# A change to a kernel

A Trainium2 kernel in raw Bass. Each change is traced through the code before it is run; then its result is given, and at the end why.

## The inputs

From the reference program:

~~~python
D_MODEL = 2048
BATCH = 1
SEQ = 256
DEPTH = 2
CHUNK = 64
N_MIXERS = 3
NORM_EPS = 1e-6
NEG = -1e30
D_FF = -(-8 * D_MODEL // (3 * 256)) * 256
CONV_WIDTH = 31
MLA_HEADS = D_MODEL // 128
Q_LORA_RANK = 512
KV_LORA_RANK = 512
QK_NOPE_DIM = 128
QK_ROPE_DIM = 64
V_HEAD_DIM = 128
MLA_ROPE_THETA = 10000.0
Q_BLOCK = 128
SWA_HEAD_DIM = 64
SWA_HEADS = D_MODEL // SWA_HEAD_DIM
SWA_KV_HEADS = SWA_HEADS // 8
WINDOW = 128
WINDOW_CHUNKS = WINDOW // CHUNK
SWA_ROPE_THETA = 150000.0
N_CONV_LAYERS = len(range(0, DEPTH, N_MIXERS))
N_MLA_LAYERS = len(range(1, DEPTH, N_MIXERS))
N_SWA_LAYERS = len(range(2, DEPTH, N_MIXERS))
kernel_name = 'hybrid_chunk_causal_conv_mla_swa_encoder'
~~~

The reference program's inputs, by name, type and shape:

~~~text
x: float32 [1, 256, 2048]
positions: int32 [1, 256]
attn_norm_g: float32 [2, 2048]
ffn_norm_g: float32 [2, 2048]
final_norm_g: float32 [2048]
conv_w_pw1: float32 [1, 2048, 4096]
conv_b_pw1: float32 [1, 4096]
conv_w_dw: float32 [1, 31, 2048]
conv_b_dw: float32 [1, 2048]
conv_ln_g: float32 [1, 2048]
conv_ln_b: float32 [1, 2048]
conv_w_pw2: float32 [1, 2048, 2048]
conv_b_pw2: float32 [1, 2048]
mla_w_dq: float32 [1, 2048, 512]
mla_q_norm_g: float32 [1, 512]
mla_w_uq: float32 [1, 512, 3072]
mla_w_dkv: float32 [1, 2048, 576]
mla_kv_norm_g: float32 [1, 512]
mla_w_ukv: float32 [1, 512, 4096]
mla_w_o: float32 [1, 2048, 2048]
swa_w_qkv: float32 [0, 2048, 2560]
swa_b_qkv: float32 [0, 2560]
swa_sinks: float32 [0, 32]
swa_w_o: float32 [0, 2048, 2048]
swa_b_o: float32 [0, 2048]
ffn_w_gate: float32 [2, 2048, 5632]
ffn_w_up: float32 [2, 2048, 5632]
ffn_w_down: float32 [2, 5632, 2048]
~~~

## The kernel

This version passes the check below. Parts that the changes do not touch are left out, as marked.

~~~python
from contextlib import ExitStack
import numpy as np
import concourse.bass as bass
from concourse import mybir
from concourse.alu_op_type import AluOpType as ALU
F32 = mybir.dt.float32
F32R = mybir.dt.float32r
I32 = mybir.dt.int32
ACT = mybir.ActivationFunctionType
AX = mybir.AxisListType
P = 128
D = 2048
S = 256
TT = S // P
KT = D // P
DFF = 5632
CH = 512
GK = 4
KG = KT // GK
RING = 4
LANDED = 64
EPS = 1e-6
TAPS = 31
HALO = TAPS - 1
CC = D // CH
CM = CH // P
HALVES = 2 * CC
PE_TAPS_LAST = 14
DVE_STEPS = 2 * TAPS
HEADS = 16
NOPE = 128
ROPE = 64
VD = 128
LORA = 512
LT = LORA // P
QH = NOPE + ROPE
KVH = NOPE + VD
PAIRS = HEADS // 2
SM_SCALE = float(QH) ** -0.5
NEG = -1e30
FC = DFF // CH
G_PW1 = 0
G_PW2 = G_PW1 + 2 * CC * KG
G_FFN0 = G_PW2 + CC * KG
G_DQ = G_FFN0 + 3 * FC * KG
G_DKV = G_DQ + KG
G_KR = G_DKV + KG
G_ATT = G_KR + 1
G_WO = G_ATT + 2 * PAIRS
G_FFN1 = G_WO + CC * KG
R_ATTN, R_FFN, R_LNG, R_LNB, R_BDW, R_QN, R_KVN = 0, 32, 64, 80, 96, 112, 116
R_ALL = 120
PI_DIGITS = 314159265358979323846264338327950288419716939937510582097494
TWO_PI = 2 * PI_DIGITS / 10 ** 59
TURN_BITS = 12
TURN_PIECES = 5
# ... lines 57 to 63 left out
def encoder(nc, x, positions, attn_norm_g, ffn_norm_g, final_norm_g, conv_w_pw1, conv_b_pw1, conv_w_dw,
# ... lines 65 to 67 left out
    with ctx:
        def sb(name, shape, dt=F32):
            return ctx.enter_context(nc.sbuf_tensor(name, shape, dt))
        def sem(name):
            return ctx.enter_context(nc.semaphore(name))
        resid = sb("resid", [P, TT, D])
        ytmp = sb("ytmp", [P, TT, D])
        x_hi = sb("x_hi", [P, KT, S], F32R)
        with nc.sbuf_tensor("x_f", [P, KT, S], F32) as x_f:
            pass
        x_lo = sb("x_lo", [P, KT, S], F32R)
        raw = sb("raw", [P, RING, GK * CH])
        w_hi = sb("w_hi", [P, RING, GK * CH], F32R)
        with nc.sbuf_tensor("below_diag", [P, 2, GK * CH], F32):
            with nc.sbuf_tensor("diag_last", [P, 2, PE_TAPS_LAST, P], F32) as diag_last:
                pass
        w_lo = sb("w_lo", [P, RING, GK * CH], F32R)
        a_hi = sb("a_hi", [P, 2, LT, S], F32R)
        a_lo = sb("a_lo", [P, 2, LT, S], F32R)
        row_bc = sb("row_bc", [P, D])
        scratch = sb("scratch", [P, 3584])
        ident = sb("ident", [P, P])
        tap_col = sb("tap_col", [P, TAPS, KT])
        vec_col = sb("vec_col", [P, R_ALL])
# ... lines 92 to 107 left out
        ps = ctx.enter_context(nc.psum_tensor("ps", [P, 8, 512], F32))
# ... lines 109 to 111 left out
        ang, a_top, a_low, frac, turns, whole, pos_f, pos_i = [scratch[:, S * n:S * n + S] for n in range(8)]
        vbuf = scratch[:, 0:CM * (S + HALO)].rearrange("p (m s) -> p m s", m=CM)
        o = CM * (S + HALO)
        acc = scratch[:, o:o + CM * S].rearrange("p (m s) -> p m s", m=CM)
# ... lines 116 to 140 left out
        def hi32(ap):
            return ap.bitcast(F32)
# ... lines 143 to 146 left out
        final_g_in = sem("final_g_in")
        raw_in = [sem(f"raw_in{n}") for n in range(RING)]
        hi_done = sem("hi_done")
        lo_dve = sem("lo_dve")
        group_used = sem("group_used")
        consts = sem("consts")
        vec_t = sem("vec_t")
# ... lines 154 to 159 left out
        y_act = sem("y_act")
        y_dve = sem("y_dve")
        x_tr = sem("x_tr")
        xf_act = sem("xf_act")
        xf_dve = sem("xf_dve")
        xhi_done = sem("xhi_done")
        xlo_done = sem("xlo_done")
        glu_sig_done = sem("glu_sig_done")
        glu_done = sem("glu_done")
        conv_step = sem("conv_step")
        diag_done = sem("diag_done")
        row_done = sem("row_done")
        conv_tr = sem("conv_tr")
# ... lines 173 to 203 left out
        stored = sem("stored")
        def val(n0, i=None, per=0):
            return n0 if i is None else i * per + n0
        def wait_lo(eng, g, i=None, per=0):
            eng.wait_ge(lo_dve, val(g - G_PW2 + 1, i, per))
        def norm_counts(n):
            return KT * (n - 1)
        def small_inputs():
            def rows(v):
                return v.rearrange("(t p) -> t p", p=P)
            return [(vec_row[R_ATTN:R_ATTN + 32, :], attn_norm_g.rearrange("l (t p) -> (l t) p", p=P)),
                    (vec_row[R_FFN:R_FFN + 32, :], ffn_norm_g.rearrange("l (t p) -> (l t) p", p=P)),
                    (vec_row[R_LNG:R_LNG + KT, :], rows(conv_ln_g[0])), (vec_row[R_LNB:R_LNB + KT, :], rows(conv_ln_b[0])),
                    (vec_row[R_BDW:R_BDW + KT, :], rows(conv_b_dw[0])), (vec_row[R_QN:R_QN + LT, :], rows(mla_q_norm_g[0])),
                    (vec_row[R_KVN:R_KVN + LT, :], rows(mla_kv_norm_g[0])), (bias1_row, rows(conv_b_pw1[0])),
                    (tap_row, conv_w_dw[0].rearrange("w (t p) -> (w t) p", p=P).rearrange("(q r) p -> r q p", q=4)),
                    (freq[:, :], inv_freq)]
        block = ctx.enter_context(nc.Block())
        @block.sync
        def _(sp):
            def load(src, g, i=None, per=0, cols=CH, tiles=GK):
                slot = g % RING
                if g < G_PW2 + RING:
                    sp.wait_ge(group_used, g - RING + 1)
                else:
                    wait_lo(sp, g - RING, i, per)
                sp.dma_start(raw[:, slot, 0:tiles * cols].rearrange("p (k n) -> p k n", k=tiles),
                             src).then_inc(raw_in[slot], LANDED)
            def tile_rows(w, rows, cols):
                return w.rearrange("(k p) n -> p k n", p=P)[:, rows, cols]
            x_t = x[0].rearrange("(t p) d -> p t d", p=P)
            small = small_inputs()
            for t in range(TT):
                sp.dma_start(resid[:, t, :], x_t[:, t, :]).then_inc(x_in[t], 16)
            w1 = conv_w_pw1[0].rearrange("(k p) (h n) -> p k h n", p=P, h=2)
            def pw1_loads(s):
                for j in range(KG):
                    g = G_PW1 + KG * s + j
                    slot = g % RING
                    if g >= RING:
                        sp.wait_ge(group_used, g - RING + 1)
                    dst = raw[:, slot, :].rearrange("p (k h n) -> p k h n", k=GK, h=2)
                    for h in range(2):
                        if s == 0 and j == 1 and h == 0:
                            for n in range(len(small) // 2):
                                sp.dma_start(*small[n]).then_inc(small_in, 16)
                            sp.wait_ge(small_in, 16 * 10)
                        sp.dma_start(dst[:, :, h, :], w1[:, GK * j:GK * j + GK, h, CH // 2 * s:CH // 2 * (s + 1)]
                                     ).then_inc(raw_in[slot], LANDED // 2)
            for s in range(HALVES):
                pw1_loads(s)
            def square_loads(w, g0):
                for j in range(KG):
                    load(tile_rows(w, slice(GK * j, GK * j + GK), slice(0, CH)), g0 + j)
                with sp.Fori(0, CC - 1) as i:
                    for j in range(KG):
                        load(tile_rows(w, slice(GK * j, GK * j + GK), bass.ds(i * CH + CH, CH)), g0 + KG + j, i, KG)
            square_loads(conv_w_pw2[0], G_PW2)
            def ffn_loads(l, g0):
                wg, wu, wd = ffn_w_gate[l], ffn_w_up[l], ffn_w_down[l]
                def up(g, c, i=None, per=0):
                    base = 0 if i is None else i * CH
                    for n, w in ((0, wg), (1, wu)):
                        for j in range(KG):
                            load(tile_rows(w, slice(GK * j, GK * j + GK), bass.ds(base + CH * c, CH)),
                                 g + KG * n + j, i, per)
                def down(g, c, i=None, per=0):
                    base = 0 if i is None else i * CH
                    for n in range(CC):
                        load(wd[bass.ds(base + CH * c, CH), CH * n:CH * n + CH].rearrange("(k p) n -> p k n", p=P),
                             g + n, i, per)
                up(g0, 0)
                with sp.Fori(0, FC - 1) as i:
                    up(g0 + 2 * KG, 1, i, 3 * KG)
                    down(g0 + 4 * KG, 0, i, 3 * KG)
                down(g0 + 3 * KG * FC - KG, FC - 1)
# ... lines 280 to 310 left out
        def _(pool):
            pool.memset(ident[:, :], 0.0).then_inc(consts, 1)
            pool.wait_ge(consts, 1)
            pool.affine_select(out=ident[:, :], in_=ident[:, :], compare_op=ALU.not_equal, fill=1.0, base=0,
                               pattern=[[-1, P]], channel_multiplier=1).then_inc(consts, 1)
            pool.wait_ge(rstd_ready, RSTD[3])
            half = ROPE // 2
            eye = ident[:, :].rearrange("p (h r) -> p h r", h=2)
            swap2 = swap.rearrange("p (h r) -> p h r", h=2)
            pool.tensor_scalar(swap2[:, :, 0:half], eye[:, :, half:ROPE], -1.0, None, ALU.mult).then_inc(swaps, 1)
            pool.tensor_copy(swap2[:, :, half:ROPE], eye[:, :, 0:half]).then_inc(swaps, 1)
            pool.wait_ge(swaps, 2)
            for n in range(2):
                pool.tensor_copy(twice[:, ROPE * n:ROPE * n + ROPE], ident[0:ROPE, 0:ROPE]).then_inc(swaps, 1)
                pool.tensor_copy(swap_twice[:, ROPE * n:ROPE * n + ROPE], swap[0:ROPE, 0:ROPE]).then_inc(swaps, 1)
            pool.memset(mask, 0.0).then_inc(swaps, 1)
            pool.wait_ge(swaps, 7)
            pool.memset(mask[0:64, 64:128], NEG).then_inc(swaps, 1)
            pool.memset(mask[0:64, 320:384], NEG).then_inc(swaps, 1)
            pool.wait_ge(final_g_in, 16)
            for idx, (n, t) in enumerate(FINAL):
                pool.wait_ge(out_added, ADDED[5] + TT * CC * (FC - 1) + idx + 1)
                pool.tensor_tensor(ytmp[:, t, CH * n:CH * n + CH], resid[:, t, CH * n:CH * n + CH],
                                   row_bc[:, CH * n:CH * n + CH], ALU.mult).then_inc(scaled_g, 1)
        @block.scalar
        def _(act):
# ... lines 337 to 339 left out
            act.wait_ge(consts, 2)
            act.activation(esum[:, 0:1], ident[:, 0:1], ACT.Square).then_inc(warm, 1)
            act.wait_ge(warm, 1)
            def hi(g, i=None, per=0):
                slot = g % RING
                act.wait_ge(raw_in[slot], val(LANDED * (g // RING + 1), i, LANDED * per // RING))
                if g >= G_PW2 + RING:
                    act.wait_ge(group_used, val(g - RING + 1, i, per))
                act.activation(w_hi[:, slot, :], raw[:, slot, :], ACT.Copy).then_inc(hi_done, 1)
            def first_norm(gain):
                act.wait_ge(x_in[0], 16)
                act.activation(ytmp[:, 0, :], resid[:, 0, :], ACT.Square, accum_out=stat[:, 0:1]).then_inc(sq_act, 1)
                act.wait_ge(x_in[1], 16)
                act.activation(ytmp[:, 1, D // 2:], resid[:, 1, D // 2:], ACT.Square, accum_out=ssq[:, 1, 0:1]).then_inc(sq_act, 1)
                act.dma_start(row_bc[:, :], conv_b_pw2[0:1, :].to_broadcast([P, D])).then_inc(bias2_in, 16)
                act.wait_ge(rstd_ready, 1)
                for n in range(CC):
                    act.activation(ytmp[:, 0, CH * n:CH * n + CH], resid[:, 0, CH * n:CH * n + CH], ACT.Copy,
                                   scale=rstd[:, 0:1]).then_inc(y_act, 1)
                act.wait_ge(vec_done, 1)
                for b in range(0, KT // 2, 2):
                    act.wait_ge(x_tr, b + 1)
                    for k in (2 * b, 2 * b + 1):
                        act.activation(x_f[:, k, :], ps[:, b, S * (k % 2):S * (k % 2) + S], ACT.Copy,
                                       scale=vec_col[:, gain + k:gain + k + 1]).then_inc(xf_act, 1)
            def chunk_hi(norm, n, gain):
                for kk in range(GK):
                    k = GK * n + kk
                    if kk % 2 == 0:
                        act.wait_ge(x_tr, XT[norm] + k // 2 + 1)
                    act.activation(x_hi[:, k, :], ps[:, TBANK[norm][n] + kk // 2, S * (kk % 2):S * (kk % 2) + S],
                                   ACT.Copy, scale=vec_col[:, gain + k:gain + k + 1]).then_inc(xhi_done, 1)
            def norm(norm, gain, done=0):
                for n in range(done, CC):
                    chunk_hi(norm, n, gain)
                act.wait_ge(out_added, ADDED[norm])
                act.activation(ytmp[:, 0, :], resid[:, 0, :], ACT.Square, accum_out=stat[:, 0:1]).then_inc(sq_act, 1)
            first_norm(R_ATTN)
            act.wait_ge(vec_done, 3)
            for mm in range(2):
                for w in range(PE_TAPS_LAST):
                    act.activation(diag_last[:, mm, w, :], ident[:, :], ACT.Copy,
                                   scale=tap_col[:, w, KT - 2 + mm:KT - 1 + mm]).then_inc(diag_done, 1)
            def gate_sigmoid(s):
                u = s % 2
                act.wait_ge(group_used, G_PW1 + KG * s + KG)
                if s >= 2:
                    act.wait_ge(glu_done, 2 * (s - 1))
                for mm in range(2):
                    col = KT + 2 * s + mm
                    act.activation(glu_sig[:, 2 * u + mm, :], ps[:, 2 * u + 1, S * mm:S * mm + S], ACT.Sigmoid,
                                   bias=bias1_col[:, col:col + 1]).then_inc(glu_sig_done, 1)
            def rows_out(s):
                for t in range(TT):
                    act.wait_ge(conv_tr, TT * s + t + 1)
                    act.activation(ytmp[:, t, CH // 2 * s:CH // 2 * (s + 1)], ps[:, 4 + 2 * (s % 2) + t, 0:CH // 2],
                                   ACT.Copy).then_inc(row_done, 1)
            for s in range(HALVES - 1):
                gate_sigmoid(s)
                if s > 0:
                    rows_out(s - 1)
            hi(G_PW2)
            hi(G_PW2 + 1)
            gate_sigmoid(HALVES - 1)
            rows_out(HALVES - 2)
            hi(G_PW2 + 2)
            hi(G_PW2 + 3)
            rows_out(HALVES - 1)
            act.wait_ge(rstd_ready, 2)
            for c in range(CC):
                act.activation(ytmp[:, 0, CH * c:CH * c + CH], ytmp[:, 0, CH * c:CH * c + CH], ACT.Identity,
                               bias=shift[:, 0:1], scale=rstd[:, 0:1]).then_inc(y_act, 1)
            def gain_and_sigmoid(b):
                act.wait_ge(x_tr, XT[1] + b + 1)
# ... lines 414 to 429 left out
            def square(g0):
                for j in range(3):
                    hi(g0 + 4 + j)
                with act.Fori(0, CC - 1) as i:
                    for j in range(KG):
                        hi(g0 + 7 + j, i, KG)
# ... lines 436 to 440 left out
                def gate_sig(used, i=None):
                    for t in range(TT):
                        act.wait_ge(group_used, val(used, i, 12))
                        act.activation(ff_sig[:, t, :], ps[:, t, :], ACT.Sigmoid,
                                       scale=rstd[:, t:t + 1]).then_inc(ff_sig_done, 1)
                def hidden(c0, i=None):
                    for b in range(2):
                        act.wait_ge(ff_tr, val(2 * (FC * l + c0) + b + 1, i, 2))
                        act.activation(a_hi[:, 0, 2 * b:2 * b + 2, :].rearrange("p k s -> p (k s)"), ps[:, 4 + b, :],
                                       ACT.Copy).then_inc(ahi_done, 1)
# ... lines 451 to 484 left out
            def latent_hi(which, bank, gain):
                for k in range(LT):
                    if k % 2 == 0:
                        act.wait_ge(lat_tr, 2 * which + k // 2 + 1)
                    act.activation(a_hi[:, which, k, :], ps[:, bank + k // 2, S * (k % 2):S * (k % 2) + S], ACT.Copy,
                                   scale=vec_col[:, gain + k:gain + k + 1]).then_inc(ahi_done, 1)
# ... lines 491 to 555 left out
        def _(dve):
            links = [0]
            def link(ins):
                links[0] += 1
                ins.then_inc(chain, 1)
                dve.wait_ge(chain, links[0])
            def lo(g, i=None, per=0):
                dve.wait_ge(hi_done, val(g - G_PW2 + 1, i, per))
                dve.tensor_tensor(w_lo[:, g % RING, :], raw[:, g % RING, :], hi32(w_hi[:, g % RING, :]),
                                  ALU.subtract).then_inc(lo_dve, 1)
            def inv_sqrt(root=rstd, c=slice(0, TT)):
                link(dve.tensor_scalar(newton[:, c].bitcast(I32), stat[:, c].bitcast(I32), 1, None, ALU.logical_shift_right))
                link(dve.tensor_scalar(root[:, c].bitcast(I32), newton[:, c].bitcast(I32), -1.0, float(0x5F3759DF),
                                       ALU.mult, ALU.add))
                for step in range(3):
                    link(dve.scalar_tensor_tensor(newton[:, c], root[:, c], -0.5, root[:, c], ALU.mult, ALU.mult))
                    link(dve.tensor_tensor(newton[:, c], newton[:, c], stat[:, c], ALU.mult))
                    last = dve.scalar_tensor_tensor(root[:, c], newton[:, c], 1.5, root[:, c], ALU.add, ALU.mult)
                    if step < 2:
                        link(last)
                return last
            def mean_square(n, width):
                dve.wait_ge(sq_act, n)
                link(dve.tensor_scalar(stat[:, :], stat[:, :], 1.0 / width, EPS, ALU.mult, ALU.add))
            def chunk_lo(norm, n, gain):
                for kk in range(GK):
                    k = GK * n + kk
                    if kk % 2 == 0:
                        dve.wait_ge(xhi_done, norm_counts(norm) + k + 2)
                    dve.scalar_tensor_tensor(x_lo[:, k, :], ps[:, TBANK[norm][n] + kk // 2, S * (kk % 2):S * (kk % 2) + S],
                                             vec_col[:, gain + k:gain + k + 1], hi32(x_hi[:, k, :]),
                                             ALU.mult, ALU.subtract).then_inc(xlo_done, 1)
            def square_sum(norm):
                link(dve.tensor_tensor_reduce(out=ytmp[:, 1, :], in0=resid[:, 1, :], in1=resid[:, 1, :], scale=1.0,
                                              scalar=0.0, op0=ALU.mult, op1=ALU.add, accum_out=stat[:, 1:2]))
                mean_square(SQ[norm], D)
                inv_sqrt().then_inc(rstd_ready, 1)
            def first_norm(gain):
                link(dve.tensor_tensor_reduce(out=ytmp[:, 1, 0:D // 2], in0=resid[:, 1, 0:D // 2], in1=resid[:, 1, 0:D // 2],
                                              scale=1.0, scalar=0.0, op0=ALU.mult, op1=ALU.add, accum_out=stat[:, 1:2]))
                dve.wait_ge(sq_act, SQ[0])
                link(dve.tensor_tensor(stat[:, 1:2], stat[:, 1:2], ssq[:, 1, 0:1], ALU.add))
                mean_square(SQ[0], D)
                inv_sqrt().then_inc(rstd_ready, 1)
                dve.wait_ge(rstd_ready, RSTD[0])
                for n in range(CC):
                    dve.tensor_scalar(ytmp[:, 1, CH * n:CH * n + CH], resid[:, 1, CH * n:CH * n + CH], rstd[:, 1:2],
                                      None, ALU.mult).then_inc(y_dve, 1)
                dve.wait_ge(vec_t, 1)
                dve.tensor_copy(vec_col[:, :], ps[:, 6, 0:R_ALL]).then_inc(vec_done, 1)
                dve.tensor_copy(bias1_col[:, :], ps[:, 6, P:P + 2 * KT]).then_inc(vec_done, 1)
                dve.tensor_copy(tap_col[:, :, :].rearrange("p w t -> p (w t)"), ps[:, 7, 0:TAPS * KT]).then_inc(vec_done, 1)
                dve.wait_ge(vec_done, 3)
                for b in range(1, KT // 2, 2):
                    dve.wait_ge(x_tr, b + 1)
                    for k in (2 * b, 2 * b + 1):
                        dve.tensor_scalar(x_f[:, k, :], ps[:, b, S * (k % 2):S * (k % 2) + S],
                                          vec_col[:, gain + k:gain + k + 1], None, ALU.mult).then_inc(xf_dve, 1)
            def norm(norm, gain, done=0):
                for n in range(done, CC):
                    chunk_lo(norm, n, gain)
                dve.wait_ge(out_added, ADDED[norm])
                square_sum(norm)
# ... lines 619 to 623 left out
            for t in range(TT):
                dve.tensor_tensor(resid[:, t, :], resid[:, t, :], row_bc[:, :], ALU.add).then_inc(out_added, 1)
            dve.memset(vbuf[:, :, 0:HALO], 0.0).then_inc(conv_step, 1)
            def conv_half(s):
                u = s % 2
                w0 = 0 if s < HALVES - 1 else PE_TAPS_LAST
                dve.wait_ge(group_used, G_PW1 + KG * s + KG)
                for mm in range(2):
                    m, tile = 2 * u + mm, 2 * s + mm
                    dve.wait_ge(glu_sig_done, tile + 1)
                    dve.scalar_tensor_tensor(vbuf[:, m, HALO:], ps[:, 2 * u, S * mm:S * mm + S],
                                             bias1_col[:, tile:tile + 1], glu_sig[:, m, :],
                                             ALU.add, ALU.mult).then_inc(glu_done, 1)
                if s >= 2:
                    dve.wait_ge(conv_tr, TT * (s - 1))
                for w in range(w0, TAPS):
                    if s == HALVES - 2 and w == TAPS - 8:
                        lo(G_PW2)
                    for mm in range(2):
                        m, tile = 2 * u + mm, 2 * s + mm
                        if w == w0:
                            dve.wait_ge(glu_done, tile + 1)
                            dve.tensor_scalar(acc[:, m, :], vbuf[:, m, w:w + S], tap_col[:, w, tile:tile + 1],
                                              vec_col[:, R_BDW + tile:R_BDW + tile + 1],
                                              ALU.mult, ALU.add).then_inc(conv_step, 1)
                            continue
                        dve.wait_ge(conv_step, 1 + DVE_STEPS * s + 2 * (w - w0) + mm - 1)
                        dve.scalar_tensor_tensor(acc[:, m, :], vbuf[:, m, w:w + S], tap_col[:, w, tile:tile + 1],
                                                 acc[:, m, :], ALU.mult, ALU.add).then_inc(conv_step, 1)
                if s > 0:
                    row_stats(s - 1)
            def row_stats(s):
                for t in range(TT):
                    dve.wait_ge(row_done, TT * s + t + 1)
                    last = dve.bn_stats(bn[:, t, s, :], ytmp[:, t, CH // 2 * s:CH // 2 * (s + 1)])
                return last
# ... lines 660 to 670 left out
            def silu(b):
                dve.wait_ge(z_sig_done, b + 1)
                if b >= 2:
                    dve.wait_ge(xlo_done, norm_counts(1) + 2 * b - 2)
                dve.tensor_tensor(z_act[:, b % 2, :], z_buf[:, b % 2, :], z_sig[:, b % 2, :],
                                  ALU.mult).then_inc(z_act_done, 1)
            silu(0)
            for b in range(KT // 2):
# ... lines 679 to 681 left out
                dve.tensor_tensor(x_lo[:, 2 * b:2 * b + 2, :].rearrange("p k s -> p (k s)"), z_act[:, b % 2, :],
                                  hi32(x_hi[:, 2 * b:2 * b + 2, :]).rearrange("p k s -> p (k s)"),
                                  ALU.subtract).then_inc(xlo_done, 2)
                if b % 2 == 0 and b // 2 < KG - 1:
                    lo(G_PW2 + b // 2 + 1)
            def rope_angle():
                dve.wait_ge(xlo_done, norm_counts(1) + KT)
                dve.wait_ge(pos_in, 16)
                link(dve.tensor_copy(pos_f, pos_i.bitcast(I32)))
                link(dve.tensor_scalar(ang, pos_f, freq[:, 0:1], None, ALU.mult))
                link(dve.tensor_scalar(a_top.bitcast(I32), ang.bitcast(I32), -4096, None, ALU.bitwise_and))
                link(dve.tensor_tensor(a_low, ang, a_top, ALU.subtract))
                link(dve.memset(turns, 0.0))
            def rope_turns(n):
                piece = turn_pieces()[TURN_PIECES - 1 - n]
                for part in (a_low, a_top):
                    link(dve.tensor_scalar(whole.bitcast(I32), part, piece, None, ALU.mult))
                    link(dve.scalar_tensor_tensor(frac, part, piece, whole.bitcast(I32), ALU.mult, ALU.subtract))
                    link(dve.tensor_tensor(turns, turns, frac, ALU.add))
# ... lines 701 to 708 left out
            def add_block(g0, n):
                for t in range(TT):
                    dve.wait_ge(group_used, g0 + KG * n + KG)
                    cols = slice(CH * n, CH * n + CH)
                    dve.tensor_tensor(resid[:, t, cols], resid[:, t, cols], ps[:, TT * n + t, :],
                                      ALU.add).then_inc(out_added, 1)
# ... lines 715 to 737 left out
            def square(g0):
                def add(i=None):
                    for t in range(TT):
                        dve.wait_ge(group_used, val(g0 + KG if i is None else g0 + 2 * KG, i, KG))
                        if i is None:
                            cols, src = slice(0, CH), ps[:, t, :]
                        else:
                            cols = bass.ds(i * CH + CH, CH)
                            src = ps[:, bass.ds(i * TT + TT + t, 1), :].rearrange("p b n -> p (b n)")
                        dve.tensor_tensor(resid[:, t, cols], resid[:, t, cols], src, ALU.add).then_inc(out_added, 1)
                for j in range(3):
                    lo(g0 + 4 + j)
                add()
                with dve.Fori(0, CC - 1) as i:
                    for j in range(KG):
                        lo(g0 + 7 + j, i, KG)
                    add(i)
# ... lines 755 to 776 left out
                def gate_mul(c0, i=None):
                    for t in range(TT):
                        dve.wait_ge(ff_sig_done, val(2 * (FC * l + c0) + t + 1, i, 2))
                        dve.scalar_tensor_tensor(ff_h[:, t, :], ps[:, t, :], rstd[:, t:t + 1], ff_sig[:, t, :],
                                                 ALU.mult, ALU.mult).then_inc(ff_h_done, 1)
# ... lines 782 to 868 left out
            def pair_raw(g, h, i=None):
                dve.wait_ge(group_used, val(g + 1, i, 4))
                dve.tensor_copy(q_raw, ps[:, 1, 0:S]).then_inc(q_raw_done, 1)
                dve.wait_ge(q_raw_done, val(3 * h + 1, i, 6))
                dve.tensor_tensor(rope_a, q_raw, cosT[:, :], ALU.mult).then_inc(q_raw_done, 1)
            def pair_project(g, h, i=None):
                lo(g + 3, i, 4)
                pair_raw(g, h, i)
                lo(g + 4, i, 4)
                pair_queries(h, i)
# ... lines 879 to 885 left out
            def pair_keys(g, h, i=None):
                dve.wait_ge(group_used, val(g + 2, i, 4))
                dve.tensor_copy(v_sb.rearrange("p t f -> p (t f)"), ps[:, 3, :]).then_inc(v_done, 1)
            def pair_queries(h, i=None):
                dve.wait_ge(qr_swapped, val(h + 1, i, 2))
                dve.tensor_tensor(rope_b, ps[:, 1, S:2 * S], sinT[:, :], ALU.mult).then_inc(q_raw_done, 1)
                dve.wait_ge(q_raw_done, val(3 * h + 3, i, 6))
                dve.tensor_tensor(qrT, rope_a, rope_b, ALU.add).then_inc(qr_done, 1)
# ... lines 894 to 934 left out
        def _(pe):
            def w_rows(tensor, slot, cols=CH):
                return tensor[:, slot, 0:(GK * CH // cols) * cols].rearrange("p (k n) -> p k n", n=cols)
            def product(dst, pairs, first, last, skip=False):
                for n, (lhsT, rhs) in enumerate(pairs):
                    ins = pe.matmul(dst, lhsT, rhs, start=first and n == 0, stop=last and n == len(pairs) - 1,
                                    skip_group_check=skip)
                return ins
            def three(a_h, a_l, b_h, b_l):
                return [(a_h, b_h), (a_h, b_l), (a_l, b_h)]
# ... lines 945 to 957 left out
            def transposes(n, y_count):
                for b in range(KT // 2):
                    if n == 0 and b == 6:
                        pe.wait_ge(vec_done, 3)
                    if b % 2 == 0:
                        pe.wait_ge(y_act, y_count + b // 2 + 1)
                        pe.wait_ge(y_dve, y_count + b // 2 + 1)
                    for kk in range(2):
                        for t in range(TT):
                            ins = pe.transpose(ps[:, b, S * kk + P * t:S * kk + P * t + P],
                                               ytmp[:, t, P * (2 * b + kk):P * (2 * b + kk) + P], ident[:, :])
                    ins.then_inc(x_tr, 1)
# ... lines 970 to 987 left out
            def channel_half(s):
                u = s % 2
                for j in range(KG):
                    if j == 1 and s >= 2:
                        conv_rows(s - 2)
                    g = G_PW1 + KG * s + j
                    pe.wait_ge(raw_in[g % RING], LANDED * (g // RING + 1))
                    w = w_rows(raw, g % RING)
                    if s == 0:
                        pe.wait_ge(xf_act, GK // 2 * (j + 1))
                        pe.wait_ge(xf_dve, GK // 2 * (j + 1))
                    if s >= 2 and j == 0:
                        pe.wait_ge(glu_done, 2 * (s - 1))
                    for kk in range(GK):
                        k = GK * j + kk
                        for m in range(CM):
                            ins = product(ps[:, 2 * u + m // 2, S * (m % 2):S * (m % 2) + S],
                                          [(w[:, kk, P * m:P * m + P], x_f[:, k, :])],
                                          k == 0 and m % 2 == 0, k == KT - 1, skip=True)
                    ins.then_inc(group_used, 1)
            def conv_rows(s):
                u = s % 2
                pe.wait_ge(conv_step, 1 + DVE_STEPS * (s + 1))
                for t in range(TT):
                    for mm in range(2):
                        ins = pe.transpose(ps[:, 4 + 2 * u + t, P * mm:P * mm + P], acc[:, 2 * u + mm, P * t:P * t + P],
                                           ident[:, :])
                    ins.then_inc(conv_tr, 1)
            def conv_rows_last():
                s = HALVES - 1
                pe.wait_ge(diag_done, 2 * PE_TAPS_LAST)
                for mm in range(2):
                    pe.wait_ge(glu_done, 2 * s + mm + 1)
                    for w in range(PE_TAPS_LAST):
                        for t in range(TT):
                            product(ps[:, 6 + t, P * mm:P * mm + P],
                                    [(vbuf[:, 2 + mm, w + P * t:w + P * t + P], diag_last[:, mm, w, :])],
                                    mm == 0 and w == 0, False, skip=True)
                pe.wait_ge(conv_step, 1 + DVE_STEPS * s + 2 * (TAPS - PE_TAPS_LAST))
                for t in range(TT):
                    for mm in range(2):
                        ins = product(ps[:, 6 + t, P * mm:P * mm + P],
                                      [(acc[:, 2 + mm, P * t:P * t + P], ident[:, :])], False, True, skip=True)
                    ins.then_inc(conv_tr, 1)
            for s in range(HALVES):
                channel_half(s)
            conv_rows(HALVES - 2)
            conv_rows_last()
            pe.wait_ge(row_done, TT * HALVES)
            transposes(1, CC)
            def square(g0, x_count, between=None):
                for j in range(KG):
                    if between is not None and j == KG - 1:
                        between()
                    token_group(g0 + j, None, 0, j, [ps[:, t, :] for t in range(TT)], x_hi, x_lo, GK * j, KG,
                                x_count=x_count)
                with pe.Fori(0, CC - 1) as i:
                    dst = [ps[:, bass.ds(i * TT + TT + t, 1), :].rearrange("p b n -> p (b n)") for t in range(TT)]
                    for j in range(KG):
                        token_group(g0 + KG + j, i, KG, j, dst, x_hi, x_lo, GK * j, KG)
# ... lines 1048 to 1108 left out
                def between(n):
                    if n == 3:
                        pe.wait_ge(xlo_done, norm_counts(3) + GK)
                    if n >= 1:
                        residual_transposes(3, n - 1, ADDED[3] - TT * CC)
# ... lines 1114 to 1117 left out
            def chunks_to_ffn(norm, added):
                residual_transposes(norm, 0, added)
                residual_transposes(norm, 1, added)
                residual_transposes(norm, 2, added)
# ... lines 1122 to 1190 left out
                        def values(w):
                            return w[:, k, :].rearrange("p (a n) -> p a n", a=2)[:, :, NOPE:KVH]
# ... lines 1193 to 1211 left out
            def pair_queries(h, i=None):
                pe.wait_ge(q_raw_done, val(3 * h + 1, i, 6))
                pe.matmul(ps[:, 1, S:2 * S], swap, q_raw, start=True, stop=True).then_inc(qr_swapped, 1)
# ... lines 1215 to 1227 left out
            KEYS = (slice(0, P), slice(P, 2 * P), slice(2 * P, 3 * P))
# ... lines 1229 to 1244 left out
ADDED = {2: TT + TT * CC, 3: TT + TT * CC * (1 + FC), 5: TT + TT * CC * (2 + FC), 6: TT + TT * CC * (2 + 2 * FC)}
XT = {0: 0, 1: KT // 2, 2: KT, 3: 3 * KT // 2, 5: 2 * KT}
TBANK = {0: (0, 2, 4, 6), 2: (0, 2, 4, 6), 3: (2, 0, 2, 4), 5: (0, 2, 4, 6)}
RSTD = {0: 1, 2: 3, 3: 4, 5: 7, 6: 8}
SQ = {0: 2, 2: 3, 3: 4, 5: 7}
AHI = {0: 0, 1: 2 * FC + 2 * LT}
TILE_END = ((CC - 1, 0), (CC - 1, 1))
FINAL = [(0, 0), (0, 1), (1, 0), (1, 1), (2, 0), (3, 0), (2, 1), (3, 1)]
_INS = ['x', 'positions', 'attn_norm_g', 'ffn_norm_g', 'final_norm_g', 'conv_w_pw1', 'conv_b_pw1', 'conv_w_dw',
        'conv_b_dw', 'conv_ln_g', 'conv_ln_b', 'conv_w_pw2', 'conv_b_pw2', 'mla_w_dq', 'mla_q_norm_g', 'mla_w_uq',
        'mla_w_dkv', 'mla_kv_norm_g', 'mla_w_ukv', 'mla_w_o', 'ffn_w_gate', 'ffn_w_up', 'ffn_w_down']
def kernel(**inputs):
# ... lines 1257 to 1263 left out
    named.append(("inv_freq", np.tile(freqs, P // len(freqs)).reshape(P, 1)))
    for name, a in named:
        arrays[f"in_{name}_dram"] = a
        args.append(nc.dram_tensor(f"in_{name}_dram", a.shape, mybir.dt.from_np(a.dtype), kind="ExternalInput").ap())
    args.append(nc.dram_tensor("out_0_dram", (1, S, D), F32, kind="ExternalOutput").ap())
# ... lines 1269 to 1272 left out
~~~

## The check

Each version is built for the chip and then run in the instruction-level simulator with its race detector on. The run must end, and the outputs must be finite and agree with the reference within bounds. A version can fail by a data race, a semaphore race, a deadlock, NaN or inf, wrong values, a read of memory that it has not written, or a refusal by the build. The simulator fills memory that was never written with NaN and refuses most reads of bytes that still belong to an earlier tile.

## Change 1, to the kernel above

~~~diff
--- before.py
+++ after.py
@@ -25,8 +25,9 @@
 CC = D // CH
 CM = CH // P
 HALVES = 2 * CC
-PE_TAPS_LAST = 14
-DVE_STEPS = 2 * TAPS
+PE_TAPS = [2] * (HALVES - 1) + [14]
+DIAGS = 32
+CONV_STEPS = [1 + sum(2 * (TAPS - PE_TAPS[r]) for r in range(s)) for s in range(HALVES + 1)]
 HEADS = 16
 NOPE = 128
 ROPE = 64
@@ -42,6 +43,7 @@
 G_PW1 = 0
 G_PW2 = G_PW1 + 2 * CC * KG
 G_FFN0 = G_PW2 + CC * KG
+ACC0, ACC1 = G_PW1 + KG, G_PW2 + RING
 G_DQ = G_FFN0 + 3 * FC * KG
 G_DKV = G_DQ + KG
 G_KR = G_DKV + KG
@@ -73,15 +75,12 @@
         resid = sb("resid", [P, TT, D])
         ytmp = sb("ytmp", [P, TT, D])
         x_hi = sb("x_hi", [P, KT, S], F32R)
-        with nc.sbuf_tensor("x_f", [P, KT, S], F32) as x_f:
-            pass
         x_lo = sb("x_lo", [P, KT, S], F32R)
         raw = sb("raw", [P, RING, GK * CH])
         w_hi = sb("w_hi", [P, RING, GK * CH], F32R)
-        with nc.sbuf_tensor("below_diag", [P, 2, GK * CH], F32):
-            with nc.sbuf_tensor("diag_last", [P, 2, PE_TAPS_LAST, P], F32) as diag_last:
-                pass
         w_lo = sb("w_lo", [P, RING, GK * CH], F32R)
+        with nc.sbuf_tensor("diag", [P, DIAGS, P], F32) as diag:
+            pass
         a_hi = sb("a_hi", [P, 2, LT, S], F32R)
         a_lo = sb("a_lo", [P, 2, LT, S], F32R)
         row_bc = sb("row_bc", [P, D])
@@ -147,6 +146,8 @@
         final_g_in = sem("final_g_in")
         raw_in = [sem(f"raw_in{n}") for n in range(RING)]
         hi_done = sem("hi_done")
+        neg_done = sem("neg_done")
+        lo_acc = [sem(f"lo_acc{n}") for n in range(RING)]
         lo_dve = sem("lo_dve")
         group_used = sem("group_used")
         consts = sem("consts")
@@ -160,8 +161,6 @@
         y_act = sem("y_act")
         y_dve = sem("y_dve")
         x_tr = sem("x_tr")
-        xf_act = sem("xf_act")
-        xf_dve = sem("xf_dve")
         xhi_done = sem("xhi_done")
         xlo_done = sem("xlo_done")
         glu_sig_done = sem("glu_sig_done")
@@ -204,10 +203,15 @@
         stored = sem("stored")
         def val(n0, i=None, per=0):
             return n0 if i is None else i * per + n0
+        def diag_of(s, mm, w):
+            return diag[:, PE_TAPS[s] * mm + w + (0 if s == HALVES - 1 else 2 * PE_TAPS[-1]), :]
         def wait_lo(eng, g, i=None, per=0):
-            eng.wait_ge(lo_dve, val(g - G_PW2 + 1, i, per))
+            if ACC0 <= g < ACC1:
+                eng.wait_ge(lo_acc[g % RING], 16 * ((g - ACC0) // RING + 1))
+            else:
+                eng.wait_ge(lo_dve, val(g + 1 if g < ACC0 else g - (ACC1 - ACC0) + 1, i, per))
         def norm_counts(n):
-            return KT * (n - 1)
+            return KT * n
         def small_inputs():
             def rows(v):
                 return v.rearrange("(t p) -> t p", p=P)
@@ -223,10 +227,7 @@
         def _(sp):
             def load(src, g, i=None, per=0, cols=CH, tiles=GK):
                 slot = g % RING
-                if g < G_PW2 + RING:
-                    sp.wait_ge(group_used, g - RING + 1)
-                else:
-                    wait_lo(sp, g - RING, i, per)
+                wait_lo(sp, g - RING, i, per)
                 sp.dma_start(raw[:, slot, 0:tiles * cols].rearrange("p (k n) -> p k n", k=tiles),
                              src).then_inc(raw_in[slot], LANDED)
             def tile_rows(w, rows, cols):
@@ -241,7 +242,7 @@
                     g = G_PW1 + KG * s + j
                     slot = g % RING
                     if g >= RING:
-                        sp.wait_ge(group_used, g - RING + 1)
+                        wait_lo(sp, g - RING)
                     dst = raw[:, slot, :].rearrange("p (k h n) -> p k h n", k=GK, h=2)
                     for h in range(2):
                         if s == 0 and j == 1 and h == 0:
@@ -258,7 +259,9 @@
                 with sp.Fori(0, CC - 1) as i:
                     for j in range(KG):
                         load(tile_rows(w, slice(GK * j, GK * j + GK), bass.ds(i * CH + CH, CH)), g0 + KG + j, i, KG)
-            square_loads(conv_w_pw2[0], G_PW2)
+            for n in range(CC):
+                for j in range(KG):
+                    load(tile_rows(conv_w_pw2[0], slice(GK * j, GK * j + GK), slice(CH * n, CH * n + CH)), G_PW2 + KG * n + j)
             def ffn_loads(l, g0):
                 wg, wu, wd = ffn_w_gate[l], ffn_w_up[l], ffn_w_down[l]
                 def up(g, c, i=None, per=0):
@@ -313,6 +316,10 @@
             pool.wait_ge(consts, 1)
             pool.affine_select(out=ident[:, :], in_=ident[:, :], compare_op=ALU.not_equal, fill=1.0, base=0,
                                pattern=[[-1, P]], channel_multiplier=1).then_inc(consts, 1)
+            for g in range(ACC0, ACC1):
+                slot = g % RING
+                pool.wait_ge(neg_done, g - ACC0 + 1)
+                pool.dma_start(hi32(w_lo[:, slot, :]), raw[:, slot, :], accum_op=ALU.add).then_inc(lo_acc[slot], 16)
             pool.wait_ge(rstd_ready, RSTD[3])
             half = ROPE // 2
             eye = ident[:, :].rearrange("p (h r) -> p h r", h=2)
@@ -343,25 +350,25 @@
             def hi(g, i=None, per=0):
                 slot = g % RING
                 act.wait_ge(raw_in[slot], val(LANDED * (g // RING + 1), i, LANDED * per // RING))
-                if g >= G_PW2 + RING:
+                if g >= RING:
                     act.wait_ge(group_used, val(g - RING + 1, i, per))
                 act.activation(w_hi[:, slot, :], raw[:, slot, :], ACT.Copy).then_inc(hi_done, 1)
+            def hi_and_negative(g):
+                slot = g % RING
+                hi(g)
+                act.activation(w_lo[:, slot, :], raw[:, slot, :], ACT.Copy, scale=-1.0).then_inc(neg_done, 1)
             def first_norm(gain):
                 act.wait_ge(x_in[0], 16)
                 act.activation(ytmp[:, 0, :], resid[:, 0, :], ACT.Square, accum_out=stat[:, 0:1]).then_inc(sq_act, 1)
                 act.wait_ge(x_in[1], 16)
                 act.activation(ytmp[:, 1, D // 2:], resid[:, 1, D // 2:], ACT.Square, accum_out=ssq[:, 1, 0:1]).then_inc(sq_act, 1)
                 act.dma_start(row_bc[:, :], conv_b_pw2[0:1, :].to_broadcast([P, D])).then_inc(bias2_in, 16)
+                hi(G_PW1)
                 act.wait_ge(rstd_ready, 1)
                 for n in range(CC):
                     act.activation(ytmp[:, 0, CH * n:CH * n + CH], resid[:, 0, CH * n:CH * n + CH], ACT.Copy,
                                    scale=rstd[:, 0:1]).then_inc(y_act, 1)
                 act.wait_ge(vec_done, 1)
-                for b in range(0, KT // 2, 2):
-                    act.wait_ge(x_tr, b + 1)
-                    for k in (2 * b, 2 * b + 1):
-                        act.activation(x_f[:, k, :], ps[:, b, S * (k % 2):S * (k % 2) + S], ACT.Copy,
-                                       scale=vec_col[:, gain + k:gain + k + 1]).then_inc(xf_act, 1)
             def chunk_hi(norm, n, gain):
                 for kk in range(GK):
                     k = GK * n + kk
@@ -375,11 +382,16 @@
                 act.wait_ge(out_added, ADDED[norm])
                 act.activation(ytmp[:, 0, :], resid[:, 0, :], ACT.Square, accum_out=stat[:, 0:1]).then_inc(sq_act, 1)
             first_norm(R_ATTN)
+            for n in range(CC):
+                chunk_hi(0, n, R_ATTN)
+                if n < KG - 1:
+                    hi(G_PW1 + n + 1)
             act.wait_ge(vec_done, 3)
-            for mm in range(2):
-                for w in range(PE_TAPS_LAST):
-                    act.activation(diag_last[:, mm, w, :], ident[:, :], ACT.Copy,
-                                   scale=tap_col[:, w, KT - 2 + mm:KT - 1 + mm]).then_inc(diag_done, 1)
+            def diagonals(s, lo_=0, hi_=2 * PE_TAPS[0]):
+                for n in range(lo_, hi_):
+                    mm, w = n // PE_TAPS[s], n % PE_TAPS[s]
+                    act.activation(diag_of(s, mm, w), ident[:, :], ACT.Copy,
+                                   scale=tap_col[:, w, 2 * s + mm:2 * s + mm + 1]).then_inc(diag_done, 1)
             def gate_sigmoid(s):
                 u = s % 2
                 act.wait_ge(group_used, G_PW1 + KG * s + KG)
@@ -394,16 +406,20 @@
                     act.wait_ge(conv_tr, TT * s + t + 1)
                     act.activation(ytmp[:, t, CH // 2 * s:CH // 2 * (s + 1)], ps[:, 4 + 2 * (s % 2) + t, 0:CH // 2],
                                    ACT.Copy).then_inc(row_done, 1)
-            for s in range(HALVES - 1):
+            diagonals(0)
+            for s in range(HALVES):
+                g = G_PW1 + KG * (s + 1)
+                hi_and_negative(g)
+                if s >= 2:
+                    rows_out(s - 2)
+                    diagonals(s - 1)
+                if s < HALVES - 1:
+                    diagonals(HALVES - 1, 4 * s, 4 * s + 4)
+                hi_and_negative(g + 1)
+                hi_and_negative(g + 2)
                 gate_sigmoid(s)
-                if s > 0:
-                    rows_out(s - 1)
-            hi(G_PW2)
-            hi(G_PW2 + 1)
-            gate_sigmoid(HALVES - 1)
+                hi_and_negative(g + 3)
             rows_out(HALVES - 2)
-            hi(G_PW2 + 2)
-            hi(G_PW2 + 3)
             rows_out(HALVES - 1)
             act.wait_ge(rstd_ready, 2)
             for c in range(CC):
@@ -560,7 +576,7 @@
                 ins.then_inc(chain, 1)
                 dve.wait_ge(chain, links[0])
             def lo(g, i=None, per=0):
-                dve.wait_ge(hi_done, val(g - G_PW2 + 1, i, per))
+                dve.wait_ge(hi_done, val(g + 1, i, per))
                 dve.tensor_tensor(w_lo[:, g % RING, :], raw[:, g % RING, :], hi32(w_hi[:, g % RING, :]),
                                   ALU.subtract).then_inc(lo_dve, 1)
             def inv_sqrt(root=rstd, c=slice(0, TT)):
@@ -606,11 +622,9 @@
                 dve.tensor_copy(bias1_col[:, :], ps[:, 6, P:P + 2 * KT]).then_inc(vec_done, 1)
                 dve.tensor_copy(tap_col[:, :, :].rearrange("p w t -> p (w t)"), ps[:, 7, 0:TAPS * KT]).then_inc(vec_done, 1)
                 dve.wait_ge(vec_done, 3)
-                for b in range(1, KT // 2, 2):
-                    dve.wait_ge(x_tr, b + 1)
-                    for k in (2 * b, 2 * b + 1):
-                        dve.tensor_scalar(x_f[:, k, :], ps[:, b, S * (k % 2):S * (k % 2) + S],
-                                          vec_col[:, gain + k:gain + k + 1], None, ALU.mult).then_inc(xf_dve, 1)
+                for n in range(CC):
+                    chunk_lo(0, n, gain)
+                    lo(G_PW1 + n)
             def norm(norm, gain, done=0):
                 for n in range(done, CC):
                     chunk_lo(norm, n, gain)
@@ -626,19 +640,17 @@
             dve.memset(vbuf[:, :, 0:HALO], 0.0).then_inc(conv_step, 1)
             def conv_half(s):
                 u = s % 2
-                w0 = 0 if s < HALVES - 1 else PE_TAPS_LAST
+                w0 = PE_TAPS[s]
                 dve.wait_ge(group_used, G_PW1 + KG * s + KG)
+                if s >= 2:
+                    dve.wait_ge(conv_tr, TT * (s - 1))
                 for mm in range(2):
                     m, tile = 2 * u + mm, 2 * s + mm
                     dve.wait_ge(glu_sig_done, tile + 1)
                     dve.scalar_tensor_tensor(vbuf[:, m, HALO:], ps[:, 2 * u, S * mm:S * mm + S],
                                              bias1_col[:, tile:tile + 1], glu_sig[:, m, :],
                                              ALU.add, ALU.mult).then_inc(glu_done, 1)
-                if s >= 2:
-                    dve.wait_ge(conv_tr, TT * (s - 1))
                 for w in range(w0, TAPS):
-                    if s == HALVES - 2 and w == TAPS - 8:
-                        lo(G_PW2)
                     for mm in range(2):
                         m, tile = 2 * u + mm, 2 * s + mm
                         if w == w0:
@@ -647,7 +659,7 @@
                                               vec_col[:, R_BDW + tile:R_BDW + tile + 1],
                                               ALU.mult, ALU.add).then_inc(conv_step, 1)
                             continue
-                        dve.wait_ge(conv_step, 1 + DVE_STEPS * s + 2 * (w - w0) + mm - 1)
+                        dve.wait_ge(conv_step, CONV_STEPS[s] + 2 * (w - w0) + mm - 1)
                         dve.scalar_tensor_tensor(acc[:, m, :], vbuf[:, m, w:w + S], tap_col[:, w, tile:tile + 1],
                                                  acc[:, m, :], ALU.mult, ALU.add).then_inc(conv_step, 1)
                 if s > 0:
@@ -682,8 +694,6 @@
                 dve.tensor_tensor(x_lo[:, 2 * b:2 * b + 2, :].rearrange("p k s -> p (k s)"), z_act[:, b % 2, :],
                                   hi32(x_hi[:, 2 * b:2 * b + 2, :]).rearrange("p k s -> p (k s)"),
                                   ALU.subtract).then_inc(xlo_done, 2)
-                if b % 2 == 0 and b // 2 < KG - 1:
-                    lo(G_PW2 + b // 2 + 1)
             def rope_angle():
                 dve.wait_ge(xlo_done, norm_counts(1) + KT)
                 dve.wait_ge(pos_in, 16)
@@ -991,48 +1001,48 @@
                     if j == 1 and s >= 2:
                         conv_rows(s - 2)
                     g = G_PW1 + KG * s + j
-                    pe.wait_ge(raw_in[g % RING], LANDED * (g // RING + 1))
-                    w = w_rows(raw, g % RING)
+                    wh, wl = w_rows(w_hi, g % RING), w_rows(w_lo, g % RING)
+                    def halves(low, first, last):
+                        for kk in range(GK):
+                            k = GK * j + kk
+                            for m in range(CM):
+                                cols = slice(P * m, P * m + P)
+                                pairs = [(wl[:, kk, cols], x_hi[:, k, :])] if low else \
+                                    [(wh[:, kk, cols], x_hi[:, k, :]), (wh[:, kk, cols], x_lo[:, k, :])]
+                                ins = product(ps[:, 2 * u + m // 2, S * (m % 2):S * (m % 2) + S], pairs,
+                                              first and k == 0 and m % 2 == 0, last and k == KT - 1, skip=True)
+                        return ins
                     if s == 0:
-                        pe.wait_ge(xf_act, GK // 2 * (j + 1))
-                        pe.wait_ge(xf_dve, GK // 2 * (j + 1))
+                        pe.wait_ge(hi_done, g + 1)
+                        pe.wait_ge(xlo_done, GK * (j + 1))
+                    else:
+                        wait_lo(pe, g)
                     if s >= 2 and j == 0:
                         pe.wait_ge(glu_done, 2 * (s - 1))
-                    for kk in range(GK):
-                        k = GK * j + kk
-                        for m in range(CM):
-                            ins = product(ps[:, 2 * u + m // 2, S * (m % 2):S * (m % 2) + S],
-                                          [(w[:, kk, P * m:P * m + P], x_f[:, k, :])],
-                                          k == 0 and m % 2 == 0, k == KT - 1, skip=True)
-                    ins.then_inc(group_used, 1)
+                    halves(False, True, False)
+                    if s == 0:
+                        wait_lo(pe, g)
+                    halves(True, False, True).then_inc(group_used, 1)
             def conv_rows(s):
                 u = s % 2
-                pe.wait_ge(conv_step, 1 + DVE_STEPS * (s + 1))
+                pe.wait_ge(diag_done, 8 * s + 8 if 0 < s < HALVES - 1 else (4 if s == 0 else 8 * (HALVES - 1)))
+                for mm in range(2):
+                    pe.wait_ge(glu_done, 2 * s + mm + 1)
+                    for w in range(PE_TAPS[s]):
+                        for t in range(TT):
+                            product(ps[:, 4 + 2 * u + t, P * mm:P * mm + P],
+                                    [(vbuf[:, 2 * u + mm, w + P * t:w + P * t + P], diag_of(s, mm, w))],
+                                    mm == 0 and w == 0, False, skip=True)
+                pe.wait_ge(conv_step, CONV_STEPS[s + 1])
                 for t in range(TT):
                     for mm in range(2):
-                        ins = pe.transpose(ps[:, 4 + 2 * u + t, P * mm:P * mm + P], acc[:, 2 * u + mm, P * t:P * t + P],
-                                           ident[:, :])
-                    ins.then_inc(conv_tr, 1)
-            def conv_rows_last():
-                s = HALVES - 1
-                pe.wait_ge(diag_done, 2 * PE_TAPS_LAST)
-                for mm in range(2):
-                    pe.wait_ge(glu_done, 2 * s + mm + 1)
-                    for w in range(PE_TAPS_LAST):
-                        for t in range(TT):
-                            product(ps[:, 6 + t, P * mm:P * mm + P],
-                                    [(vbuf[:, 2 + mm, w + P * t:w + P * t + P], diag_last[:, mm, w, :])],
-                                    mm == 0 and w == 0, False, skip=True)
-                pe.wait_ge(conv_step, 1 + DVE_STEPS * s + 2 * (TAPS - PE_TAPS_LAST))
-                for t in range(TT):
-                    for mm in range(2):
-                        ins = product(ps[:, 6 + t, P * mm:P * mm + P],
-                                      [(acc[:, 2 + mm, P * t:P * t + P], ident[:, :])], False, True, skip=True)
+                        ins = product(ps[:, 4 + 2 * u + t, P * mm:P * mm + P],
+                                      [(acc[:, 2 * u + mm, P * t:P * t + P], ident[:, :])], False, True, skip=True)
                     ins.then_inc(conv_tr, 1)
             for s in range(HALVES):
                 channel_half(s)
             conv_rows(HALVES - 2)
-            conv_rows_last()
+            conv_rows(HALVES - 1)
             pe.wait_ge(row_done, TT * HALVES)
             transposes(1, CC)
             def square(g0, x_count, between=None):
~~~

### Trace

1. The hunks, in order.
   - Constants: `PE_TAPS` is seven 2s and a 14, `DIAGS` is 32, and `CONV_STEPS`, `ACC0`=4 and `ACC1`=36 are new.
   - SBUF: `x_f` and `diag_last` go. `diag` is allocated and released before `a_hi`, so it lies under `a_hi`/`a_lo`.
   - Semaphores: `neg_done` and `lo_acc[4]` come, `xf_act` and `xf_dve` go.
   - Helpers: `diag_of` is new, `wait_lo` gets two branches, and `norm_counts(n)` becomes KT*n.
   - SP: raw slots are freed by `wait_lo`, and the pw2 loads are unrolled.
   - Pool: 32 accumulating DMAs into `w_lo`.
   - ACT: `hi(0..3)`, `chunk_hi(0,n)`, `diagonals`, `hi_and_negative(4..35)`.
   - DVE: `chunk_lo(0,n)` and `lo(0..3)` come, the pw2 `lo` calls go, the `conv_tr` wait moves up, and `w0` is 2 or 14.
   - PE: `channel_half` uses hi/lo halves, and `conv_rows` takes taps for every s.

2. Space and aliasing. `diag` is 32*128*4 = 16384 B. `a_hi` is 2*4*256*4 = 8192 B and `a_lo` is the same, so `diag` ends exactly where `row_bc` begins. The printed writers of `a_hi` are `hidden` (after `ff_tr`) and `latent_hi`, both behind PE work that follows `conv_rows(7)`. The peak does not grow. Whether an unprinted view also lies on `a_hi` or `w_hi` early is left out.

3. Start-up. ACT `hi(0)` waits `raw_in[0]` >= 64, and SP issues both halves of group 0 before any `small_in` wait. After `vec_done` >= 1, `chunk_hi(0,0)` waits `x_tr` >= 1 and reads banks 0 and 1, then `hi(1)` runs. DVE `chunk_lo(0,0)` waits `xhi_done` >= 0+0+2, so both ACT reads of bank 0 are done before DVE reads it. `lo(0)` then waits `hi_done` >= 1. At n=3, banks 6 and 7 held the vector transposes, but `transposes` waits `vec_done` >= 3 at b == 6. No cycle is present.

4. PE s=0. j=0 waits `hi_done` >= 1 and `xlo_done` >= 4. Four `xlo_done` mean that banks 0 and 1 were read by DVE, and by ACT before it. `channel_half(0)` writes only those two. The low half waits `lo_dve` >= 1. For j=3 the values are 4, 16 and 4. Banks 2 to 7 come later, after `xlo_done` 16.

5. Accumulation flags. Does any start clear a partial sum? In `halves(False, True, False)` start is set only for k=0, m even, first pair. m odd finds clear bits in the same bank and overwrites. The low half never starts. The Trainium skill's PSUM page describes exactly this idiom for disjoint columns of one bank. The products are wh*xh, wh*xl and wl*xh.

6. Ring semaphores. `wait_lo(4)` is `lo_acc[0]` >= 16, `wait_lo(20)` is `lo_acc[0]` >= 80, and `wait_lo(35)` is `lo_acc[3]` >= 128. Pool DMA g issues at `neg_done` >= g-3. Could two DMAs share one semaphore in flight? DMA g+4 needs neg(g+4), which needs `group_used` >= g+1, which needs PE past `wait_lo(g)`. The full 16 had arrived, so this is closed.

7. Memory of the ring. SP overwrites raw slot g only after `lo_acc` for g-4, and that DMA followed ACT's `hi` and negative of g-4. For g=4..7 the wait is `lo_dve` >= g-3, which follows `hi_done`. ACT overwrites `w_hi` and `w_lo` after `group_used` >= g-3, so PE has read both. The DMA reads `w_lo` after `neg_done`, with no other accumulator on those bytes.

8. Operand of the DMA. It is issued from Pool, as the skill's DMA page demands for accumulate. Both sides are F32 through `hi32`, so there is no cast. The sum is raw minus the rounded raw, exact in fp32, while PE reads those bytes as F32R. Whether the builder objects to F32-written bytes read as F32R is something the Trainium skill does not say. The residual carries few significant bits, so values are sound.

9. Count shift. `lo` for g=36 waits `hi_done` >= 37. Hi calls 0..35 give 36 and the next gives 37. `lo_dve` for 36 is 36-32+1 = 5: four from pw1, then `lo(36)`. The DVE `lo` calls of pw2 still start at G_PW2+4 = 36. `load` inside Fori starts at g>=48 and so stays in the `lo_dve` branch, while static pw2 loads take g-4 = 28..43 across both branches. `token_group` is partly left out, so its own counts cannot be checked.

10. Norm counts. Norm 0 now adds 16 to `xhi_done` and `xlo_done`. `silu(2)` waits 16+4-2 = 18, and `rope_angle` waits 32. Both follow the new sums.

11. Diagonals. Slots for s<7 are 28..31, and for s=7 0..27. Counts: `diagonals(0)` 4, ACT loop 0 gives 8, loop 1 12, loop 2 16 after `diagonals(1)` then 20, loop 6 ends at 52, loop 7 56. PE waits 4 for s=0, 16 for s=1, 24 for s=2, 56 for s=6 and 56 for s=7. All match. `diagonals(s-1)` overwrites 28..31 after `rows_out(s-2)`, which waited `conv_tr` of `conv_rows(s-2)`, the last reader.

12. `conv_rows(s)` writes banks 4+2u+t earlier than before, after `glu_done` 2s+1. Has ACT read the rows of s-2? DVE's glu of s follows `row_stats(s-2)` at the end of `conv_half(s-1)`, which waited those `row_done` values. The halo memset precedes glu on VectorE, which the skill calls strict FIFO, and the wait is on a later engine instruction's completion. That closes both.

13. `vbuf` overwrite: `conv_half(s)` waits `conv_tr` >= 2(s-1) before the glu writes, and `conv_rows(s-2)` reads end with that count. The move up is needed and is made. Steps: base 1+58s; w=3, mm=0 waits base+1, the w0 write of mm=0. For s=7 the base is 407 and the end 441, which is `CONV_STEPS[8]`.

14. Cycle search. ACT loop s: hi(4s+4) needs `group_used` 4s+1, given by PE j=0. `rows_out(s-2)` needs `conv_rows(s-2)` at PE j=1, with diagonals from loop s-1. hi(4s+5) needs PE j=1. `gate_sigmoid(s)` needs all four groups of s, whose lows were produced in loop s-1, and hi(4s+7) follows. PE j=0 of s needs `glu_done` 2(s-1) from `conv_half(s-2)`, whose tail needs `row_done` of s-3 from loop s-1. At s=7, `rows_out(6)` comes after `conv_rows(6)` with 56 diagonals, and DVE's `row_stats(6)` follows. Every chain points backward.

15. Weighing. No fault is found on the printed lines. The riskiest new access is the accumulating DMA into `w_lo` read by PE as F32R. Its order is closed by `wait_lo(pe, g)` with `lo_acc` counted to a full 16 per group. The remaining doubt is the F32R view at the build and the unprinted `token_group` and views. A pass is expected.

Verdict before the run: it passes the check (chance of passing: 77 in 100).

### Result

The version passed the check. It also gave the right result on a Trainium2 chip.

## Why change 1 passed

A near version failed with a data race:

~~~text
RaceCondition: Single-core race (core 0)
WRITE(raw) without proper synchronization with prior op WRITE(raw) that updates raw_in0 to 640, but this WRITE only waited on raw_in0 >= 576. Both are SDMA packets (numbered per (queue, engine) ring, over the whole run, in the order their producers registered them): prior is packets on HWDGE queue of SP (qSPDynamicHW) engines 0,1,2,3,4,5,6,7,8,9,10,11,12,13,14,15 (#75 on engine 0); current is packets on HWDGE queue of SP (qSPDynamicHW) engines 0,1,2,3,4,5,6,7,8,9,10,11,12,13,14,15 (#79 on engine 0): same ring (engine 0), but no packet from #75 up to (not including) #79 carries DMB or WB, and a [cut]
[cut]
~~~

From that version to this one:

~~~diff
--- before.py
+++ after.py
@@ -260,5 +260,7 @@
                     for j in range(KG):
                         load(tile_rows(w, slice(GK * j, GK * j + GK), bass.ds(i * CH + CH, CH)), g0 + KG + j, i, KG)
-            square_loads(conv_w_pw2[0], G_PW2)
+            for n in range(CC):
+                for j in range(KG):
+                    load(tile_rows(conv_w_pw2[0], slice(GK * j, GK * j + GK), slice(CH * n, CH * n + CH)), G_PW2 + KG * n + j)
             def ffn_loads(l, g0):
                 wg, wu, wd = ffn_w_gate[l], ffn_w_up[l], ffn_w_down[l]
~~~

The easiest place to break was the raw ring where the accumulate counts end. `wait_lo` uses `val(..., i, per)` only in its `lo_dve` branch. The branch `if ACC0 <= g < ACC1` waits for a fixed `16 * ((g - ACC0) // RING + 1)` and drops `i`.

The near version called `square_loads(conv_w_pw2[0], G_PW2)`. Its `Fori` passed g = 36+j, so `wait_lo` got 32+j, below `ACC1` = 36, and every trip waited `lo_acc` >= 128. On trip i=1 the load of group 40 went into slot 0 on that old count, with group 36 possibly still landing.

The message fits: 640 = 64*10 is group 36, and 576 = 64*9 is group 32, the group behind `lo_acc[0]` >= 128. The pair 36 and 40 is worked out from these counts.

The unrolled loop passes the true g. Group 40 calls `wait_lo(sp, 36)`, hence `lo_dve` >= 5. That `lo` follows `hi_done` >= 37, and that `hi` waited `raw_in[0]` >= 640.

The deciding rule, in the Trainium skill's DMA page and in the message, is that a shared ring does not order two DMAs' writes. On an HWDGE queue such as SP's, only a completion semaphore does.

The trace in hindsight. The forecast was right. Step 9 decided it: "static pw2 loads take g-4 = 28..43 across both branches", with the remaining `Fori` loads at g >= 48 in the `lo_dve` branch. Both facts recount correctly. It did not spell out that the `lo_acc` branch ignores `i`, which is how the near version's later trips met a stale count, and step 15 ranked the accumulating DMA as riskier.



The result settles, for this kernel, the doubt of steps 8 and 15 about bytes written through `hi32` and read as F32R, on the simulator and on the chip. Steps 2 and 9 left unprinted views and `token_group` open; the pass shows no fault there.

To carry over. When a wait helper gains a branch with a fixed count, check every call inside a runtime loop: the group number passed is that of trip 0, so later trips may take the wrong branch and meet a stale count.
